# A change to a kernel

A Trainium2 kernel in Tile. Each change is traced through the code before it is run; then its result is given, and at the end why.

## The inputs

From the reference program:

~~~python
D_MODEL = 1024
BATCH = 1
SEQ = 256
DEPTH = 2
GRID_W = 64
CTX_LEN = 256
HEAD_DIM = 64
A_HEADS = (D_MODEL // HEAD_DIM) // 2
A_KV_HEADS = 2
A_WIDTH = A_HEADS * HEAD_DIM
B_HEADS = (D_MODEL // HEAD_DIM) // 2
B_WIDTH = B_HEADS * HEAD_DIM
DECAY_LORA = 64
ICLR_LORA = 64
GATE_LORA = 128
C_HEADS = D_MODEL // HEAD_DIM
C_KV_HEADS = 4
C_WIDTH = C_HEADS * HEAD_DIM
WINDOW = 128
Q_BLOCK = 128
D_FF = 2816
N_MOD = 9
ROPE_THETA = 10000.0
EPS = 1e-6
GN_EPS = 64e-5
NEG_BIG = -1e30
A_COLS = A_WIDTH + 2 * A_KV_HEADS * HEAD_DIM
A_SPLITS = (A_WIDTH, A_WIDTH + A_KV_HEADS * HEAD_DIM)
RWKV_COLS = 3 * B_WIDTH + 2 * DECAY_LORA + 2 * ICLR_LORA + GATE_LORA
RWKV_SPLITS = (B_WIDTH, 2 * B_WIDTH, 3 * B_WIDTH, 3 * B_WIDTH + 2 * DECAY_LORA,
               3 * B_WIDTH + 2 * DECAY_LORA + 2 * ICLR_LORA)
EVEN_COLS = A_COLS + RWKV_COLS
ODD_COLS = C_WIDTH + 2 * C_KV_HEADS * HEAD_DIM
ODD_SPLITS = (C_WIDTH, C_WIDTH + C_KV_HEADS * HEAD_DIM)
ATTN_QBLOCK = 128
def setup_inputs(seed=0):
    out = dict(first_inputs(seed))
    for name, value in second_inputs(seed + 1).items():
        if name != "x":
            out[name + "_2"] = value
    return out
def setup_inputs(seed=0):
    import zlib
    import numpy as np
    out = dict(_drawn_inputs(seed))
    spreads = {}
    factors = {'q_gain': 8.0,
     'k_gain': 8.0,
     'rwkv_w2': 4.206,
     'rwkv_k_k': 6.811,
     'rwkv_k_a': 4.948,
     'rwkv_gn_w': 8.0,
     'rwkv_gn_b': 8.0,
     'sink': 8.0,
     'l0_norm_2': 5.519,
     'l0_b_mod_2': 3.897,
     'l0_mla_q_norm_2': 8.0,
     'l0_mla_w_uq_2': 4.408,
     'l0_mla_kv_norm_2': 8.0,
     'l0_mlstm_conv_b_2': 64.0,
     'l0_mlstm_b_i_2': 63.922,
     'l0_mlstm_norm_2': 6.803,
     'l1_norm_2': 3.949,
     'l1_b_mod_2': 4.035,
     'l1_gla_norm_2': 8.0,
     'l1_na_rpb_2': 8.0}
    for name, (base, spread) in spreads.items():
        noise = np.random.default_rng([zlib.crc32(name.encode()), seed]).standard_normal(out[name].shape)
        drawn = base * np.exp(spread * noise) if base else spread * noise
        out[name] = __import__('jax').numpy.asarray(drawn.astype(out[name].dtype))
    for name, factor in factors.items():
        out[name] = (out[name] * factor).astype(out[name].dtype)
    return out
~~~

## The kernel

This version passes the check below. Parts that the changes do not touch are left out, as marked.

~~~python
# ... lines 1 to 4 stand in the diff
from concourse import mybir
F32 = mybir.dt.float32
F32R = mybir.dt.float32r
AF = mybir.ActivationFunctionType
ALU = mybir.AluOpType
AX = mybir.AxisListType
PSUM = bass.MemoryType.PSUM
D = 1024
KD = 8
# ... lines 14 to 16 left out
LAT = slice(0, 256)
CTX = slice(256, 512)
BOTH = slice(0, 512)
def weave(*gens):
    gens = [g if isinstance(g, tuple) else (g, 1) for g in gens]
    while gens:
        for g in list(gens):
            for _ in range(g[1]):
                try:
                    next(g[0])
# ... lines 27 to 32 stand in the diff
            return
        yield
class Net:
    def __init__(self, es, tc, ins, out):
        self.es, self.tc, self.nc = es, tc, tc.nc
# ... lines 38 to 43 left out
        self.hp = p("h", 1)
        self.rings, self.n_ring, self.turn = [(p("ring", 1, side="right"), 3, 3)], 0, {}
# ... lines 46 to 50 left out
        self.par = {}
        small, at = self.load(self.const, "small"), 0
# ... lines 53 to 58 left out
        self.X = self.res.tile([128, KD, 512], F32, name="X")
# ... lines 60 to 63 left out
        self.one = self.const.tile([128, 1], F32, name="one")
# ... lines 65 to 74 left out
        for k, src in (("a", "c_a"), ("b", "c_b")):
# ... lines 76 to 81 left out
        t = pool.tile(list(a.shape), F32, tag="c_" + name, name="c_" + name)
        self.nc.sync.dma_start(t, a)
        self.par[name] = t
        return t
    def ring(self, es, raw, split):
        self.n_ring += 1
        self.rings.append((es.enter_context(self.tc.tile_pool(name=f"ring{self.n_ring}", bufs=1, side="right")), raw, split))
# ... lines 89 to 91 left out
        pool, raw, split = self.rings[n % len(self.rings)]
# ... lines 93 to 98 left out
    def wload(self, w, r0, kt, c0, n):
        nc = self.nc
        _, raw = self.wraw(w[r0:r0 + kt * 128, c0:c0 + n].rearrange("(k p) n -> p k n", p=128), kt, n)
        hi, lo = self.wtile("wh", F32R), self.wtile("wl", F32R)
        nc.scalar.copy(hi[:, : kt * n], raw)
        nc.vector.tensor_tensor(lo[:, : kt * n], raw, hi[:, : kt * n].bitcast(F32), ALU.subtract)
        r = lambda t: t[:, : kt * n].rearrange("p (k n) -> p k n", n=n)
        return r(hi), r(lo)
    def mm3(self, ps, a, b, first, last):
        mm = self.nc.tensor.matmul
# ... lines 109 to 115 stand in the diff
            nb = min(step, ncols - b)
            wh, wl = self.wload(w, r0, kt, c0 + b, nb)
            for s in range(0, nb, 128):
                ns = min(128, nb - s)
                q = self.psa.tile([128, 512], F32, tag="a", name="ps_pr")
                for k in range(kt):
# ... lines 122 to 127 stand in the diff
        hi, lo = h
        for s, _ in segs:
            for (wh, wl), q, m, done in tiles:
                for k in range(KD):
# ... lines 132 to 138 stand in the diff
        for k0 in range(0, kt, step):
            wh, wl = self.wload(w, k0 * 128, step, c0, ncols)
            for t in toks:
                if k0 == 0:
                    q[t] = self.psa.tile([128, 512], F32, tag="a", name="ps_pt")
                sl = slice(t * 128, t * 128 + 128)
                for k in range(k0, k0 + step):
# ... lines 146 to 151 stand in the diff
        nch_all = w.shape[1] // 512
        for g in range((nch_all + 3) // 4):
# ... lines 154 to 196 left out
            for j in (2 * g, 2 * g + 1):
                if j in fixes:
                    mul, add = fixes[j]
                    v = M[:, :, j * 8:(j + 1) * 8]
                    nc.vector.tensor_scalar(v, v, float(mul), float(add), ALU.mult, ALU.add)
# ... lines 202 to 210 stand in the diff
        self.psx = p("psx", x) if x else None
    def tick(self, n=1, left=99):
        for _ in range(n):
# ... lines 214 to 223 left out
    def rstd(self, src, ngroups, ones, ntok, eps, dst, psp=None, scale=1.0):
        nc = self.nc
        nt = ntok // 128
        ps = psp("ps_ss") if psp else self.psn.tile([128, 512], F32, tag="n", name="ps_ss")
# ... lines 228 to 230 left out
        nc.scalar.activation(dst, v, AF.Sqrt, bias=eps, scale=scale)
# ... lines 232 to 234 left out
    def stats(self, X, seg, bank=None):
        nc, pool = self.nc, self.normp
        bank = bank or (lambda name: self.psn.tile([128, 512], F32, tag="n", name=name))
# ... lines 238 to 247 left out
        ps = bank("ps_nb")
# ... lines 249 to 252 left out
    def ahead(self, seg, bank=None):
        self.early[seg.start] = self.stats(self.X, seg, bank)
    def split(self, hi, lo, src, eh, el):
        nc = self.nc
        if eh == "a":
            nc.scalar.copy(hi, src)
        elif eh == "v":
            nc.vector.tensor_copy(hi, src)
        else:
            nc.gpsimd.tensor_scalar(hi, src, 1.0, None, ALU.mult)
        (nc.gpsimd if el == "p" else nc.vector).tensor_tensor(lo, src, hi.bitcast(F32), ALU.subtract)
    def modulated(self, mod, segs):
        hi, lo, post = mod
# ... lines 266 to 273 left out
        hi, lo = h[:, 0], h[:, 1]
# ... lines 275 to 279 left out
                t = self.normp.tile([128, 256], F32, tag="nt", name="nt", bufs=4)
# ... lines 281 to 290 left out
        nc, p, X = self.nc, self.normp, self.X
        g = self.par["gains"][:, 0:8]
        hi, lo, post = mod
# ... lines 294 to 304 left out
        ps = self.psn.tile([128, 512], F32, tag="n", name="ps_ss")
# ... lines 306 to 323 left out
        nc.vector.tensor_tensor(gg, g, self.M["s0"][:, 0, 8:16], ALU.mult)
# ... lines 325 to 329 left out
    def residual(self, ps, m, name, j, segs, X=None):
        X = self.X if X is None else X
        for s, i in segs:
            x = X[:, m, s]
            self.nc.vector.scalar_tensor_tensor(x, ps[:, s], self.M[name][:, i, j * 8 + m:j * 8 + m + 1], x, ALU.mult, ALU.add)
    def ffn(self, l, f, name, j, segs, ticks, before=lambda: None, tail=lambda: None):
# ... lines 336 to 406 left out
    def even_mixer(self, segs, ring):
        nc, tc = self.nc, self.tc
        w = self.i["even_w_in"]
        with ExitStack() as es:
            front = p = es.enter_context(tc.tile_pool(name="em", bufs=1))
# ... lines 412 to 429 left out
            kt, vt = (p.tile([128, 4, 512], F32, tag=n, name=n) for n in ("kt", "vt"))
# ... lines 431 to 442 left out
            with e2:
# ... lines 444 to 457 left out
                    def f(m, ps):
                        d = dst[m]
                        sq = pp.tile([128, 512], F32, tag="t", name="qsq", bufs=2)
                        nc.scalar.activation(sq, ps, AF.Square)
                        r = pp.tile([128, 4, 2], F32, tag="qr", name="qr", bufs=2)
                        self.rstd(sq, 2, self.par["head64"], 512, self.eps[:, 0:1], r)
                        raw = pp.tile([128, 512], F32, tag="t2", name="qraw", bufs=2)
                        nc.scalar.activation(raw, ps, AF.Copy, scale=gain)
                        rb = self.psx.tile([128, 512], F32, tag="x", name="ps_qr")
                        self.bcast_heads(pp, rb, r)
                        nc.vector.tensor_tensor(d, raw, rb, ALU.mult)
                        self.rope1(d[:, :256], LAT)
# ... lines 470 to 483 left out
                self.proj(h, w, 768, 512, 512, lambda m, ps: shift(m, ps, rt[:, m]))
                self.proj(h, w, 1792, 512, 512, lambda m, ps: shift(8 + m, ps, vt[:, m]))
                nc.vector.tensor_copy(kb[64:128], ka[0:64])
# ... lines 487 to 499 stand in the diff
        nt = r.shape[1]
        rb = pool.tile([128, nt, 2, 64], F32, tag=tag, name="rb", bufs=1)
        self.nc.vector.tensor_copy(rb, r.unsqueeze(3).to_broadcast([128, nt, 2, 64]))
        for t in range(nt):
            self.nc.tensor.transpose(ps[:, t * 128:(t + 1) * 128], rb[:, t].rearrange("p g e -> p (g e)"), self.ident)
    def attend(self, p, pss, pst, pso, heads, q0s, n, q, k, v, scale, out, pre=None, sink=None, ahead=2, reverse=False, ring=True):
        nc = self.nc
        nk, nq = n // 128, len(q0s) * 128
        units = [(m, par, b) for m in heads for par in range(2) for b in range(len(q0s))]
        E, PT = {}, {}
# ... lines 510 to 557 left out
                values(units[j][0])
            yield
# ... lines 560 to 566 stand in the diff
        for st, n0, nk in ((0, 0, 4), (1, 256, 2)):
            yield from self.attend(
# ... lines 569 to 573 left out
    def rwkv(self, es, er, front, rt, kt, vt, lora, kkr, E, attention, out):
        nc, tc = self.nc, self.tc
        pr, lw, mk = self.par["em_par"], self.par["em_lora"], self.par["em_mask"]
# ... lines 577 to 585 left out
        T = lambda name, shape, bufs=1: p.tile(shape, F32, tag=name, name=name, bufs=bufs)
        ARw = self.hp.tile([128, 2, 4, 16, 2, 32], F32, tag="h", name="ARw")
        spare = [self.wtile(tag, F32) for tag in ("wr", "wh", "wl") for _ in range(3)]
        BKw = [[spare[4 * d + m].rearrange("p (c a t) -> p c a t", a=2, t=32) for m in range(4)] for d in range(2)]
        ZT, ZM = spare[8][:, 256:512], spare[8][:, 512:1024].rearrange("p (x c) -> p x c", x=2)
# ... lines 591 to 595 left out
            half = pf.tile([128, 1], F32, name="half")
# ... lines 597 to 653 left out
        with ExitStack() as e2:
            pf = e2.enter_context(tc.tile_pool(name="rwf", bufs=1))
# ... lines 656 to 664 left out
        half = [slice(64 * x, 64 * x + 64) for x in range(2)]
        Q = lambda b: slice(32 * b, 32 * b + 32)
        VS = [T(f"VS{i}", [128, 2, 2, 4, 64]) for i in range(4)]
# ... lines 668 to 674 stand in the diff
                    nc.tensor.transpose(tr[:, m * 128:m * 128 + 128], vt[:, m, sl], self.ident)
                nc.scalar.copy(vt[:, :, sl], tr.rearrange("p (m f) -> p m f", m=4))
                if i:
                    yield
        def prepare(J, U):
            AR = U["AR"] = T("AR", [128, 2, 2, 2, 4, 64], 2)
            TM = U["TM"] = T("TM", [128, 2, 2, 4, 64], 2)
            Z = U["Z"] = T("Z", [128, 2, 4, 32], 2)
# ... lines 683 to 693 left out
            N = spare[8][:, 0:256].rearrange("p (d m t) -> p d m t", d=2, m=4)
            for k in range(2):
                for par in range(2):
# ... lines 697 to 706 stand in the diff
                    rw = half[1 - par]
                    nc.vector.tensor_tensor(AR[rw, par, k], Gv[k][rw], mgm[rw].unsqueeze(2).to_broadcast([64, 2, 4, 64]), ALU.mult)
                yield
            for d in range(2):
# ... lines 711 to 723 left out
                for par in range(2):
# ... lines 725 to 728 left out
                    e = (e[:, :, ::-1] if d else e).unsqueeze(3).to_broadcast([64, 4, 2, 64])
# ... lines 730 to 736 stand in the diff
                    for b in range(4):
# ... lines 738 to 759 left out
        order = [(d, m, par) for m in range(4) for par in range(2) for d in range(2)]
        def chain(J, U):
            AR, TM, Z = (U[n] for n in ("AR", "TM", "Z"))
            c = C0(J)
            for i in range(2):
# ... lines 765 to 778 left out
                for d, m, par in order:
                    b = qz(par, ks[d])
                    nc.tensor.matmul(up[Q(b), m], Z[Q(b), d, m], rs[Q(b), m], start=True, stop=True, tile_position=(32 * b, 32 * b))
                for d in range(2):
# ... lines 783 to 794 stand in the diff
                        nc.vector.tensor_tensor(Sn[rw, par], se[rw], Sv[rw], ALU.add)
# ... lines 796 to 808 left out
        def readout(sel, banks):
            flat = lambda t: t.rearrange("p m t -> p (m t)")
            like = lambda t, v: t.rearrange("p m (a t) -> p m a t", a=v.shape[2])
            banks = list(banks)
            def Q(name):
                banks.append(banks.pop(0))
                return P(banks[-1], name)
            rv, kv = sel(rt), sel(kt)
            gv = sel(lora[2].unsqueeze(1))[:, 0]
            yc = Q("ps_yc")
            nc.tensor.matmul(yc, self.par["centre"], rv, start=True, stop=True)
            sq, ycs = T("ysq", [128, 4, 128]), T("ycs", [128, 4, 128])
            nc.scalar.activation(flat(sq), yc, AF.Square)
            nc.vector.tensor_copy(flat(ycs), yc)
            yield
            r = T("yr", [128, 4, 2])
            self.rstd(flat(sq), 2, self.par["head64"], 512, self.eps[:, 1:2], r, Q)
            yield
            rb = Q("ps_yr")
            self.bcast_heads(p, rb, r, "ysq")
            nc.vector.tensor_tensor(flat(ycs), flat(ycs), rb, ALU.mult)
            b = Q("ps_g2")
            for m in range(4):
                nc.tensor.matmul(b[:, m * 128:m * 128 + 128], g2[:, m * 128:m * 128 + 128], gv, start=True, stop=True)
            yield
            for m in range(4):
                if m % 2:
                    nc.scalar.activation(ycs[:, m], ycs[:, m], AF.Identity, scale=gn_w[:, m:m + 1], bias=gn_b[:, m:m + 1])
                else:
                    nc.vector.tensor_scalar(ycs[:, m], ycs[:, m], gn_w[:, m:m + 1], gn_b[:, m:m + 1], ALU.mult, ALU.add)
            nc.vector.tensor_tensor(like(ycs, rv), like(ycs, rv), kv, ALU.add)
            nc.vector.tensor_tensor(rv, like(ycs, rv), like(b.rearrange("p (m t) -> p m t", m=4), rv), ALU.mult)
            yield
        span = lambda t0: lambda t: t[:, :, t0:t0 + 128].unsqueeze(2)
        ends = lambda t: t[:, :, 0:256].rearrange("p m (a t) -> p m a t", a=4)[:, :, 0::3]
        U = {}
        weave(turn_v(), prepare(0, U))
        for J in range(7):
# ... lines 847 to 850 left out
            weave(*g)
            U = Un
# ... lines 853 to 860 stand in the diff
        n = toks.stop - toks.start
        sw = self.psx.tile([128, 512], F32, tag="x", name="ps_sw")
        nc.tensor.matmul(sw[:, :n], self.par["swap"], d, start=True, stop=True)
        t = self.normp.tile([128, 256], F32, tag="nt", name="qsw", bufs=4)[:, :n]
# ... lines 865 to 914 left out
    def mla_mlstm(self, segs):
        nc, tc = self.nc, self.tc
        w = self.i["l0_w_in_2"]
        with ExitStack() as es:
            front = p = es.enter_context(tc.tile_pool(name="s0", bufs=1))
# ... lines 920 to 936 left out
            with ExitStack() as e2:
# ... lines 938 to 1006 left out
                mv = p.tile([128, 4, 4, 129], F32, tag="mv", name="mv")
                mo = p.tile([128, 4, 512], F32, tag="mo", name="mo")
# ... lines 1009 to 1018 left out
                self.proj(h, w, 2736, 1024, 512, lambda m, ps: nc.scalar.activation(z[m], ps, AF.Silu))
            with ExitStack() as e2:
# ... lines 1021 to 1030 stand in the diff
                pa, *ps = self.attn_pools(e2, 2, 1, 1)
                yield from attention(pa, ps)
            halves.append(out(es))
            yield from until(halves[0], "late")
        weave(first(), scan)
        weave(halves[0])
# ... lines 1037 to 1049 left out
        ps = self.psx.tile([128, 512], F32, tag="x", name="ps_rp")
        r = slice(64, 96)
        nc.tensor.matmul(ps[r, :256], self.par["perm2"][r], d[r, :256], start=True, stop=True, tile_position=(64, 64))
        t = self.normp.tile([128, 256], F32, tag="nt", name="rp", bufs=4)
# ... lines 1054 to 1060 left out
        ig, b, Gl = gt["ig"], gt["b"], gt["Gl"]
# ... lines 1062 to 1076 left out
        half = (slice(0, 32), slice(32, 64))
# ... lines 1078 to 1096 left out
        pb = self.psx.tile([128, 512], F32, tag="x", name="ps_gb")
# ... lines 1098 to 1112 left out
    def mla(self, pa, ps, q, k, va, z):
        nc = self.nc
        for st, n0, nk in ((1, 256, 2), (0, 0, 4)):
            def out(m, o):
                zs = z[m][:, st * 256:st * 256 + 256]
                nc.vector.tensor_tensor(zs, o, zs, ALU.mult)
            yield from self.attend(pa, *ps, range(4), (st * 256, st * 256 + 128), nk * 128,
                                   lambda h, q0: q[h][:, q0:q0 + 128], lambda h: k[h][:, n0:512],
                                   lambda h, j: va[:, j + (4 - nk), h * 64:h * 64 + 64], 96 ** -0.5, out)
# ... lines 1122 to 1125 left out
        psg = es.enter_context(tc.tile_pool(name="mlg", bufs=1, space=PSUM))
        psh = es.enter_context(tc.tile_pool(name="mlh", bufs=1, space=PSUM))
        self.spare = lambda name: pss.tile([128, 512], F32, tag="s", name=name)
        T = lambda name, shape, bufs=1: p.tile(shape, F32, tag=name, name=name, bufs=bufs)
# ... lines 1130 to 1176 left out
                u, sq = (self.normp.tile([128, 256], F32, tag="nt", name="u", bufs=4)[:, :128] for _ in range(2))
# ... lines 1178 to 1193 left out
    def gla_na(self, segs):
        nc, tc = self.nc, self.tc
        w = self.i["l1_w_in_2"]
        with ExitStack() as es:
            front = p = es.enter_context(tc.tile_pool(name="s1", bufs=1))
# ... lines 1199 to 1207 left out
            gq = [T(f"gq{h}", [128, 256]) for h in range(4)]
            gk = [T(f"gk{h}", [128, 512]) for h in range(4)]
            ls = [T(f"ls{h}", [128, 512]) for h in range(4)]
            gv, nv = T("gv", [128, 4, 512]), p.tile([128, 4, 512], F32, tag="nv", name="nv")
# ... lines 1212 to 1221 stand in the diff
                        for par in range(2):
                            d = dst[2 * m + par]
                            rw = slice(64 * par, 64 * par + 64)
                            nc.scalar.activation(d[0:64], ps[rw, :n], AF.Copy, scale=scale)
# ... lines 1226 to 1233 stand in the diff
                    self.mm3(ps[:64], [wh[:, kk], wl[:, kk]], [h[0][:, kk], h[1][:, kk]], kk == 0, kk == KD - 1)
# ... lines 1235 to 1250 left out
                for hd, a in enumerate(e):
                    nc.gpsimd.tensor_tensor(ls[hd], ls[hd], a, ALU.subtract)
# ... lines 1253 to 1277 stand in the diff
        def pre(s, h, b):
            sv = s[:, 0:256].rearrange("p (r c) -> p r c", r=4)
            nc.vector.tensor_tensor(sv, sv, nb[:, h, 2 - 2 * b:6 - 2 * b], ALU.add)
        def out(m, o):
            nc.vector.tensor_tensor(z[4 + m], o, z[4 + m], ALU.mult)
        yield from self.attend(pa, *ps, range(4), (0, 128), 512, lambda h, q0: nq[h // 2][rows(h), q0:q0 + 128],
                               lambda h: nk[h // 2][rows(h)], lambda h, j: nv[:, j, h * 64:h * 64 + 64], 0.125, out, pre, reverse=True)
    def gla(self, es, front, gq, gk, ls, gv, z, gain):
        nc, tc = self.nc, self.tc
        p = es.enter_context(tc.tile_pool(name="gl", bufs=1))
        psg = es.enter_context(tc.tile_pool(name="glg", bufs=3, space=PSUM))
        pso = es.enter_context(tc.tile_pool(name="glo", bufs=1, space=PSUM))
# ... lines 1290 to 1308 stand in the diff
            B = T("B", [128, 2])
# ... lines 1310 to 1317 left out
            c = T("c", [128, 256])
# ... lines 1319 to 1330 stand in the diff
                (nc.gpsimd if l % 2 else nc.vector).tensor_tensor(
                    v(D[:, l]), v(b), v(bs)[:, :, n - 1:n].to_broadcast([128, 128 // n, 2 * n]), ALU.subtract)
# ... lines 1333 to 1352 left out
            for l in range(7):
                n = 1 << l
# ... lines 1355 to 1368 stand in the diff
            nc.vector.tensor_tensor(qe, gq[h], E[:, 0], ALU.mult)
            nc.vector.tensor_scalar(qe[0:64, 128:256], qe[0:64, 128:256], B16[0:64, 0:1], None, ALU.mult)
# ... lines 1371 to 1407 stand in the diff
                self.bcast(rb[:, t * 128:(t + 1) * 128], r[:, t])
            nc.vector.tensor_tensor(z[h], raw, rb[:, :256], ALU.mult)
            yield
    def out_proj(self, name, src, w, mod, j, segs):
        nc, tc = self.nc, self.tc
        n = sum(s.stop - s.start for s, _ in segs)
        with ExitStack() as e2:
            pp = e2.enter_context(tc.tile_pool(name=name, bufs=1))
# ... lines 1416 to 1418 left out
            for m in range(8):
                self.split(oh[:, m], ol[:, m], src[m], "a" if m % 2 else "v", "p" if m % 3 == 2 else "v")
# ... lines 1421 to 1427 stand in the diff
            for k in ks:
                hi[k], lo[k] = place(k)
                self.split(hi[k], lo[k], src[k], "a" if k % 2 else "v", "v")
        def part(ks, ms, first):
            for m2 in ms[::2]:
                wh, wl = self.wload(w, ks[0] * 128, 4, m2 * 128, 256)
                for m in (m2, m2 + 1):
                    if first:
                        q[m] = self.psa.tile([128, 512], F32, tag="a", name="ps_pr")
                    sl = slice(128 * (m - m2), 128 * (m - m2) + 128)
                    for i, k in enumerate(ks):
                        self.mm3(q[m][:, :n], [wh[:, i, sl], wl[:, i, sl]], [hi[k], lo[k]], first and i == 0, not first and i == 3)
                        if i % 2:
                            yield
                    if not first:
                        self.residual(q[m], m, mod, j, segs)
# ... lines 1444 to 1452 left out
        if end == 6:
# ... lines 1454 to 1457 left out
            for s, i in segs:
                for m in (6, 7):
                    sl = slice(128 * (m - 6), 128 * (m - 6) + 128)
                    for x, k in enumerate(ks):
                        wh, wl = ws[x // 4]
                        self.mm3(q[m][:, s], [wh[:, x % 4, sl], wl[:, x % 4, sl]], [hi[k][:, s], lo[k][:, s]], x == 0, x == 7)
                    self.residual(q[m], m, mod, j, [(s, i)])
# ... lines 1465 to 1470 stand in the diff
        fs = {1: (1, 1)}
        segs = [(LAT, 0), (CTX, 1)]
        m0 = self.mod_steps("0", self.i["w_mod"][0], fx)
        def first():
# ... lines 1475 to 1480 left out
                      self.mod_steps("s0", self.i["l0_w_mod_2"], fs, "l0_norm"), self.mod_steps("s1", self.i["l1_w_mod_2"], fs, "l1_norm")]
        ahead = lambda: self.ahead(LAT)
# ... lines 1483 to 1522 left out
        dst = self.X[:, :, LAT]
# ... lines 1524 to 1533 left out
                t = self.normp.tile([128, 256], F32, tag="nt", name="nt", bufs=4)
# ... lines 1535 to 1540 left out
def layout(I):
    A = {}
    f = lambda a: np.ascontiguousarray(np.asarray(a))
    col = lambda a: np.asarray(a).reshape(-1, 128).T
# ... lines 1545 to 1564 left out
    pos = np.arange(256)
# ... lines 1566 to 1575 left out
    s_, t_ = np.arange(32)[:, None], np.arange(32)[None, :]
# ... lines 1577 to 1581 left out
    mask = np.tile(np.concatenate(tri + lev + [s_ == t_], axis=1).astype(np.float32), (4, 1)).reshape(2, 2, 32, -1)
# ... lines 1583 to 1587 left out
    p_, j_ = np.arange(128)[:, None], np.arange(128)[None, :]
# ... lines 1589 to 1622 left out
    ws = np.zeros((1024, 64), np.float32)
    for d in range(2):
# ... lines 1625 to 1632 stand in the diff
    A["na_mask"] = np.where((kc >= c0) & (kc < c0 + 16), np.float32(0), np.float32(-1e31))
    for k in ("l1_w_in_2", "l1_w_out_2", "l1_na_rpb_2", "l0_w_in_2", "l0_mla_w_uq_2", "l0_mla_w_ukv_2", "l0_w_out_2"):
        A[k] = f(I[k])
    for k in ("w_mod", "ffn_in", "ffn_out", "l0_w_mod_2", "l1_w_mod_2"):
        A[k] = f(I[k])
# ... lines 1638 to 1650 left out
~~~

## The check

Each version is built for the chip and then run in the instruction-level simulator with its race detector on. The run must end, and the outputs must be finite and agree with the reference within bounds. A version can fail by a data race, a semaphore race, a deadlock, NaN or inf, wrong values, a read of memory that it has not written, or a refusal by the build. The simulator fills memory that was never written with NaN and refuses most reads of bytes that still belong to an earlier tile. Tile gives a tile its slot at its first write; tiles of one tag take their slots in the order in which the code first writes them, while other ready work may be reordered; a deadlock over slots is found when the kernel is built.

## Change 1, to the kernel above

~~~diff
--- before.py
+++ after.py
@@ -1,4 +1,5 @@
 from contextlib import ExitStack
+from itertools import zip_longest
 import numpy as np
 import concourse.bass as bass
 import concourse.tile as tile
@@ -27,6 +28,11 @@
                 except StopIteration:
                     gens.remove(g)
                     break
+def weave_first(gen, *gens):
+    for _ in gen:
+        for g, n in gens:
+            for _ in range(n):
+                next(g, None)
 def until(gen, mark):
     for x in gen:
         if x == mark:
@@ -109,7 +115,13 @@
         mm(ps, a[0], b[0], start=first, stop=False)
         mm(ps, a[0], b[1], start=False, stop=False)
         mm(ps, a[1], b[0], start=False, stop=last)
-    def proj(self, h, w, c0, ncols, n, done, r0=0, kt=KD, tok=slice(0, 512)):
+    def proj(self, *a, **kw):
+        for _ in self.proj_steps(*a, **kw):
+            pass
+    def proj_t(self, *a, **kw):
+        for _ in self.proj_t_steps(*a, **kw):
+            pass
+    def proj_steps(self, h, w, c0, ncols, n, done, r0=0, kt=KD, tok=slice(0, 512)):
         hi, lo = h
         step = 1024 // kt // 128 * 128
         for b in range(0, ncols, step):
@@ -122,6 +134,7 @@
                     self.mm3(q[:ns, :n], [wh[:, k, s:s + ns], wl[:, k, s:s + ns]], [hi[:, k, tok], lo[:, k, tok]],
                              k == 0, k == kt - 1)
                 done((b + s) // 128, q)
+                yield
     def fetch(self, items):
         return [(self.wload(w, 0, KD, c0, 128), self.psa.tile([128, 512], F32, tag="a", name="ps_pr"), m, done) for w, c0, m, done in items]
     def heads(self, h, tiles, segs):
@@ -132,7 +145,7 @@
                     self.mm3(q[:, s], [wh[:, k], wl[:, k]], [hi[:, k, s], lo[:, k, s]], k == 0, k == KD - 1)
                 if s == segs[-1][0]:
                     done(m, q)
-    def proj_t(self, h, w, c0, ncols, toks, done, kt=KD):
+    def proj_t_steps(self, h, w, c0, ncols, toks, done, kt=KD):
         hi, lo = h
         step = min(kt, 1024 // ncols)
         q = {}
@@ -146,6 +159,8 @@
                     self.mm3(q[t][:, :ncols], [hi[:, k, sl], lo[:, k, sl]], [wh[:, k - k0], wl[:, k - k0]], k == 0, k == kt - 1)
                 if k0 + step == kt:
                     done(t, q[t])
+                if t % 2:
+                    yield
     def mod_steps(self, name, w, fixes, gain=None):
         nc = self.nc
         cs = self.cs["b" if name[0] == "s" else "a"]
@@ -202,9 +217,9 @@
                     if gain is not None:
                         nc.vector.tensor_tensor(v, v, self.par[gain].unsqueeze(1).to_broadcast([128, 2, 8]), ALU.mult)
             yield g
-    def psum(self, es, a, n=1, m=1, x=0):
+    def psum(self, es, a, n=1, m=1, x=0, side="left"):
         self.n_ring += 1
-        p = lambda name, b: es.enter_context(self.tc.tile_pool(name=f"{name}{self.n_ring}", bufs=b, space=PSUM))
+        p = lambda name, b: es.enter_context(self.tc.tile_pool(name=f"{name}{self.n_ring}", bufs=b, space=PSUM, side=side))
         self.psa = p("psa", a) if a else None
         self.psn = p("psn", n) if n else None
         self.psm = p("psm", m) if m else None
@@ -487,13 +502,10 @@
                 nc.vector.tensor_copy(kb[0:64], ka[64:128])
             ring.close()
             def out(e3, pb):
-                parts = []
-                def place(k):
-                    if k % 4 == 0:
-                        parts.append([pool.tile([128, 4, 512], F32R, tag=tag, name=f"o{n}", bufs=b)
-                                      for n, pool, tag, b in (("h", front, "kt" if k else "vt", 1), ("l", pb, "AR", 2))])
-                    return [t[:, k % 4] for t in parts[-1]]
-                return self.out_halves(e3, qt + [rt[:, m] for m in range(4)], place, range(4), self.i["even_w_out"], "0", 5, segs, lambda: self.ahead(LAT, self.spare))
+                R = lambda pool, tag, n, bufs=1: pool.tile([128, 4, n], F32R, tag=tag, name="o" + tag, bufs=bufs)
+                place = {0: lambda: (R(front, "vt", 512), R(pb, "AR", 512, 2)), 1: lambda: (R(pb, "VS0", 256), R(pb, "VS1", 256)),
+                         2: lambda: (R(front, "kt", 256), R(pb, "AR", 256, 2))}
+                return self.out_split(e3, qt + [rt[:, m] for m in range(4)], place, self.i["even_w_out"], "0", 5, lambda: self.ahead(LAT, self.spare))
             with ExitStack() as e3:
                 self.rwkv(e3, er, front, rt, kt, vt, lora, kkr, E, lambda e2: self.global_attention(*self.attn_pools(e2, 2, 2, 1), qt, ka, kb, va), out)
     def bcast_heads(self, pool, ps, r, tag="rb"):
@@ -560,7 +572,8 @@
     def attn_pools(self, es, ns, nt, no):
         self.n_ring += 1
         p = lambda name, b, **kw: es.enter_context(self.tc.tile_pool(name=f"{name}{self.n_ring}", bufs=b, **kw))
-        return p("at", 1), p("ats", ns, space=PSUM), p("att", nt, space=PSUM), p("ato", no, space=PSUM)
+        q = lambda name, b: p(name, b, space=PSUM, side="right")
+        return p("at", 1), q("ats", ns), q("att", nt), q("ato", no)
     def global_attention(self, p, pss, pst, pso, qt, ka, kb, va):
         nc = self.nc
         rows = lambda h: slice(64 * (h % 2), 64 * (h % 2) + 64)
@@ -668,7 +681,7 @@
         qz = lambda par, k: 2 * par + k
         def turn_v():
             for i, t in enumerate((2, 3, 0, 1)):
-                (nc.gpsimd if i % 2 else nc.vector).memset(VS[i], 0.0)
+                nc.vector.memset(VS[i], 0.0)
                 sl = slice(128 * t, 128 * t + 128)
                 tr = P("t" if i % 2 else "c", "ps_v")
                 for m in range(4):
@@ -697,10 +710,10 @@
                     (nc.scalar.copy if par else nc.vector.tensor_copy)(N[Q(qz(par, k))], Gv[k][Q(3 - 2 * par), :, :, 0:32])
             f = lambda t: t.rearrange("p d m t -> p (d m t)")
             def masked(l):
-                nb = T("Nb", [128, 2, 4, 32])
+                nb = T(f"N{l}", [128, 2, 4, 32])
                 nc.gpsimd.tensor_tensor(nb, N, lev[:, l].unsqueeze(2).to_broadcast([128, 2, 4, 32]), ALU.mult)
                 return nb
-            n1 = masked(0)
+            n1, *nbs = (masked(l) for l in range(3))
             nc.vector.tensor_tensor(ZM[:, 0].rearrange("p (x t) -> p x t", t=32), eye.unsqueeze(1).to_broadcast([128, 8, 32]), n1.rearrange("p d m t -> p (d m) t"), ALU.subtract)
             for k in range(2):
                 for par in range(2):
@@ -730,7 +743,7 @@
                     nc.vector.tensor_tensor(o, i0, e, ALU.mult)
                 yield
             for l in (1, 2):
-                nb = f(masked(l))
+                nb = f(nbs[l - 1])
                 WX = [P("w", "ps_w", 2) for _ in range(2)]
                 cols = [slice(128 * d, 128 * d + 128) for d in range(2)]
                 def each(d, out, lhsT, rhs):
@@ -783,12 +796,12 @@
                     for par in range(2):
                         (nc.scalar.copy if par else nc.vector.tensor_copy)(S[Q(3 - 2 * par), par, d], up[Q(qz(par, ks[d]))])
                 yield
-                for d, m, par in order:
+                for d, m, par in order if pos < 15 else ():
                     h = half[1 - par]
                     nc.tensor.matmul(Sv[half[par], d, m], TM[h, ks[d], d, m], S[h, par, d, m], start=True, stop=True, tile_position=(64 * (1 - par), 64 * par))
-                if pos:
+                if 0 < pos < 15:
                     se = T("se", [128, 2, 4, 64])
-                for par in range(2):
+                for par in range(2) if pos < 15 else ():
                     rw = half[par]
                     if pos:
                         nc.gpsimd.tensor_tensor(se[rw], S[rw, par], EC[rw, :, :, pos:pos + 1].to_broadcast([64, 2, 4, 64]), ALU.mult)
@@ -853,8 +866,10 @@
         ew.close()
         self.spare = lambda name: P("t", name)
         g = out(es, p)
-        weave(chain(7, U), readout(span(64), "t"), until(g, "late"))
-        weave(readout(ends, ("t", "c", "s0", "s1")))
+        def ending():
+            yield from zip_longest(chain(7, U), readout(span(64), "t"))
+            yield from readout(ends, ("t", "c", "s0", "s1"))
+        weave(ending(), (until(g, "late"), 2))
         weave(g)
     def rope1(self, d, toks):
         nc = self.nc
@@ -1021,10 +1036,10 @@
                 def out(e2):
                     hi, lo = ([p.tile([128, 512], F32R, tag=f"{n}{m}", name=f"o{n}{m}") for m in range(8)] for n in "qk")
                     return self.out_halves(e2, z, lambda k: (hi[k], lo[k]), range(4), self.i["l0_w_out_2"], "s0", 2, segs, lambda: self.ahead(LAT, self.spare))
-                self.beside(e2, self.mlstm(e2, front, gt["Gl"], gT, em, off, mqk, mv, mo, z, pr[:, 24:28]),
-                            lambda pa, ps: self.mla(pa, ps, q, k, va, z), out)
+                scan = self.mlstm(e2, front, gt["Gl"], gT, em, off, mqk, mv, mo, z, pr[:, 24:28])
+                next(scan)
+                self.beside(e2, scan, lambda pa, ps: self.mla(pa, ps, q, k, va, z), out)
     def beside(self, es, scan, attention, out):
-        next(scan)
         halves = []
         def first():
             with ExitStack() as e2:
@@ -1212,10 +1227,14 @@
             nq = [T(f"nq{m}", [128, 256]) for m in range(4)]
             nk = [p.tile([128, 512], F32, tag=f"nk{m}", name=f"nk{m}") for m in range(4)]
             nb = T("nb", [128, 8, 6, 64])
+            eo = es.enter_context(ExitStack())
+            self.psum(eo, 4, 0, 0, side="right")
+            psa = self.psa
             with ExitStack() as e2:
                 pp = e2.enter_context(tc.tile_pool(name="s1p", bufs=1))
                 self.ring(e2, 1, 1)
-                self.psum(e2, 5, 1, 0, 2)
+                self.psum(e2, 0, 1, 0, 3)
+                self.psa = psa
                 h = self.modulated(mod, segs)
                 def twice(dst, n, scale):
                     def done(m, ps):
@@ -1226,8 +1245,6 @@
                             nc.vector.tensor_scalar(d[64:128], ps[rw, :n], scale, None, ALU.mult)
                     return done
                 self.proj(h, w, 0, 256, 256, twice(gq, 256, 0.125), tok=LAT)
-                v = lambda t: t.rearrange("p (b q) -> p b q", b=2)
-                self.proj(h, w, 1056, 512, 256, lambda m, ps: nc.vector.tensor_copy(v(nq[m])[:, :, ::-1], v(ps[:, :256])), tok=LAT)
                 wh, wl = self.wload(self.i["l1_w_s"], 0, KD, 0, 64)
                 ps = self.psa.tile([128, 512], F32, tag="a", name="ps_ga")
                 for kk in range(KD):
@@ -1253,25 +1270,32 @@
                 self.proj(h, w, 256, 256, 512, twice(gk, 512, 1.0))
                 for b in range(2):
                     self.proj_t(h, w, 512 + 256 * b, 256, range(4), lambda t, ps: nc.scalar.copy(gv[:, t, 256 * b:256 * b + 256], ps[:, :256]))
-                self.proj(h, w, 2592, 1024, 256, lambda m, ps: nc.scalar.activation(z[m], ps[:, :256], AF.Silu), tok=LAT)
+            def rest():
                 rpb = self.i["l1_na_rpb_2"]
                 for i in range(2):
                     for hd in range(8):
                         src = bass.AP(tensor=rpb.tensor, offset=rpb.offset + hd * 465 + (4 + i) * 31 - 48, ap=[[1, 64], [31, 6], [1, 64]])
                         nc.sync.dma_start(nb[64 * i:64 * i + 64, hd], src)
+                yield from self.proj_steps(h, w, 1568, 512, 512, lambda m, ps: nc.scalar.copy(nk[m], ps))
                 nc.gpsimd.tensor_scalar(nb, nb, 8.0, None, ALU.mult)
                 nc.gpsimd.tensor_tensor(nb.rearrange("p h r c -> p (h r) c"), nb.rearrange("p h r c -> p (h r) c"),
                                         self.par["na_mask"].unsqueeze(1).to_broadcast([128, 48, 64]), ALU.add)
-                self.proj(h, w, 1568, 512, 512, lambda m, ps: nc.vector.tensor_copy(nk[m], ps))
                 for b in range(2):
-                    self.proj_t(h, w, 2080 + 256 * b, 256, range(4), lambda t, ps: nc.scalar.copy(nv[:, t, 256 * b:256 * b + 256], ps[:, :256]))
+                    yield from self.proj_t_steps(h, w, 2080 + 256 * b, 256, range(4), lambda t, ps: nc.scalar.copy(nv[:, t, 256 * b:256 * b + 256], ps[:, :256]))
+                yield from self.proj_steps(h, w, 2592, 1024, 256, lambda m, ps: nc.scalar.activation(z[m], ps[:, :256], AF.Silu), tok=LAT)
+                v = lambda t: t.rearrange("p (b q) -> p b q", b=2)
+                yield from self.proj_steps(h, w, 1056, 512, 256, lambda m, ps: nc.vector.tensor_copy(v(nq[m])[:, :, ::-1], v(ps[:, :256])), tok=LAT)
+                eo.close()
             with ExitStack() as e2:
                 def out(e2):
                     hi = p.tile([128, 8, 256], F32R, tag="nv", name="oh")
                     lo = [p.tile([128, 2, 256], F32R, tag=f"nk{m}", name=f"ol{m}") for m in range(4)]
                     return self.out_halves(e2, z, lambda k: (hi[:, k], lo[k // 2][:, k % 2]), range(4, 8),
                                            self.i["l1_w_out_2"], "s1", 2, segs[:1])
-                self.beside(e2, self.gla(e2, front, gq, gk, ls, gv, z, pr[:, 0:4]), lambda pa, ps: self.neighbours(pa, ps, nq, nk, nv, nb, z), out)
+                scan = self.gla(e2, front, gq, gk, ls, gv, z, pr[:, 0:4])
+                next(scan)
+                weave_first(rest(), (scan, 2))
+                self.beside(e2, scan, lambda pa, ps: self.neighbours(pa, ps, nq, nk, nv, nb, z), out)
     def neighbours(self, pa, ps, nq, nk, nv, nb, z):
         nc = self.nc
         rows = lambda h: slice(64 * (h % 2), 64 * (h % 2) + 64)
@@ -1290,19 +1314,18 @@
         T = lambda name, shape, bufs=1: p.tile(shape, F32, tag=name, name=name, bufs=bufs)
         half = (slice(0, 64), slice(64, 128))
         tau = 1 / 16
-        one = T("one", [128, 256])
-        nc.gpsimd.memset(one, 1.0)
+        one = self.one
         reset = T("reset", [128, 2, 128])
         nc.gpsimd.memset(reset, 1.0)
         nc.gpsimd.memset(reset[0:64, :, 0:1], 0.0)
         nc.gpsimd.memset(reset[64:128, :, 127:128], 0.0)
         reset = reset.rearrange("p k t -> p (k t)")
-        mask = self.par["l1_mask"].rearrange("p (l t) -> p l t", t=128)
-        big = self.hp.tile([128, 32, 256], F32, tag="h", name="QK")
-        Q, K = ([big[:, 8 * i + l] for l in range(7)] for i in range(2))
-        Q7, K7 = big[:, 7], big[:, 15]
-        for i in range(16):
-            nc.gpsimd.memset(big[:, i], 0.0)
+        mask = self.par["l1_mask"].rearrange("p (l t) -> p l t", t=32)
+        quad = lambda q: slice(32 * q, 32 * q + 32)
+        QK = T("QK", [128, 10, 256])
+        Q, K = ([QK[:, 5 * i + l] for l in range(5)] for i in range(2))
+        for i in range(10):
+            nc.gpsimd.memset(QK[:, i], 0.0)
         yield
         for h in range(4):
             b, bs = T("b", [128, 256]), T("bs", [128, 256])
@@ -1319,12 +1342,12 @@
             nc.gpsimd.memset(c[0:64, 255:256], 0.0)
             nc.gpsimd.memset(c[64:128, 0:1], 0.0)
             lc = ls[h][:, 256:512]
-            nc.vector.tensor_tensor_scan(c[0:64, 0:255][:, ::-1], one[0:64, 0:255], lc[0:64, 1:256][:, ::-1], 0.0, ALU.mult, ALU.add)
-            nc.vector.tensor_tensor_scan(c[64:128, 1:256], one[64:128, 0:255], lc[64:128, 0:255], 0.0, ALU.mult, ALU.add)
+            nc.vector.tensor_tensor_scan(c[0:64, 0:255][:, ::-1], one[0:64].to_broadcast([64, 255]), lc[0:64, 1:256][:, ::-1], 0.0, ALU.mult, ALU.add)
+            nc.vector.tensor_tensor_scan(c[64:128, 1:256], one[64:128].to_broadcast([64, 255]), lc[64:128, 0:255], 0.0, ALU.mult, ALU.add)
             nc.scalar.activation(c, c, AF.Exp, scale=tau)
             nc.vector.tensor_tensor(c, c, gk[h][:, 256:512], ALU.mult)
             yield
-            D = big[:, 16 + 7 * (h % 2):23 + 7 * (h % 2)]
+            D = T("D", [128, 7, 256])
             for l in range(7):
                 n = 1 << l
                 v = lambda t: t.rearrange("p (k t) -> p k t", t=2 * n)
@@ -1355,14 +1378,16 @@
                 for d in range(2):
                     v = lambda t: t[half[d]].rearrange("p (k u t) -> p k u t", u=2, t=n)
                     eq, ek = (nc.vector, nc.gpsimd) if l % 3 == 2 else (nc.vector, nc.vector)
-                    eq.tensor_tensor(v(Q[l])[:, :, 1 - d], v(gq[h])[:, :, 1 - d], v(D[:, l])[:, :, 1 - d], ALU.mult)
-                    ek.tensor_tensor(v(K[l])[:, :, d], v(gk[h][:, 0:256])[:, :, d], v(D[:, l])[:, :, d], ALU.mult)
+                    Dl = D[:, l]
+                    eq.tensor_tensor(v(Q[l] if l < 5 else Dl)[:, :, 1 - d], v(gq[h])[:, :, 1 - d], v(Dl)[:, :, 1 - d], ALU.mult)
+                    ek.tensor_tensor(v(K[l] if l < 5 else Dl)[:, :, d], v(gk[h][:, 0:256])[:, :, d], v(Dl)[:, :, d], ALU.mult)
                 if l % 2:
                     yield
+            W7 = T("W7", [128, 256])
             for d in range(2):
                 tq, tk = slice(128 * (1 - d), 128 * (1 - d) + 128), slice(128 * d, 128 * d + 128)
-                nc.vector.tensor_tensor(Q7[half[d], tq], gq[h][half[d], tq], E[half[d], 0, tq], ALU.mult)
-                nc.gpsimd.tensor_tensor(K7[half[d], tk], gk[h][half[d], tk], E[half[d], 1, tk], ALU.mult)
+                nc.vector.tensor_tensor(W7[half[d], tq], gq[h][half[d], tq], E[half[d], 0, tq], ALU.mult)
+                nc.gpsimd.tensor_tensor(W7[half[d], tk], gk[h][half[d], tk], E[half[d], 1, tk], ALU.mult)
             B16 = T("B16", [128, 2])
             nc.scalar.activation(B16, B, AF.Exp, scale=tau)
             qe = T("qe", [128, 256])
@@ -1371,37 +1396,55 @@
             nc.vector.tensor_scalar(qe[64:128, 0:128], qe[64:128, 0:128], B16[64:128, 1:2], None, ALU.mult)
             yield
             A = T("A", [128, 2, 256], 2)
-            for l in range(-1, 7):
-                s = psg.tile([128, 512], F32, tag="g", name="ps_gl")
-                sv = s[:, 0:256].rearrange("p (k t) -> p k t", k=2)
+            c_ = psg.tile([128, 512], F32, tag="g", name="ps_gl")
+            cv = c_[:, 0:320].rearrange("p (l k t) -> p l k t", l=5, k=2)
+            for l in range(-1, 4):
+                a, b_ = (gk[h], gq[h]) if l < 0 else (K[l], Q[l])
                 for t in range(2):
-                    ts = slice(t * 128, t * 128 + 128)
-                    a, b_ = (gk[h], gq[h]) if l < 0 else (K[l], Q[l])
-                    nc.tensor.matmul(sv[:, t], a[:, ts], b_[:, ts], start=True, stop=True)
-                dst = A.rearrange("p k (u t) -> p (k u) t", t=128)[:, 0::3]
-                m = mask[:, l + 1:l + 2].to_broadcast([128, 2, 128])
-                if l < 0:
-                    nc.vector.tensor_tensor(dst, sv, m, ALU.mult)
-                else:
-                    nc.vector.copy_predicated(dst, m.bitcast(mybir.dt.uint32), sv)
+                    for q in range(4):
+                        ts = slice(t * 128 + 32 * q, t * 128 + 32 * q + 32)
+                        nc.tensor.matmul(cv[quad(q), l + 1, t], a[:, ts], b_[:, ts], start=True, stop=True, tile_position=(0, 32 * q))
                 if l % 2:
                     yield
+            near = T("near", [128, 5, 2, 32])
+            nc.vector.tensor_tensor(near, cv, mask.unsqueeze(2).to_broadcast([128, 5, 2, 32]), ALU.mult)
+            Ad = T("Ad", [128, 2, 32])
+            nc.vector.tensor_reduce(Ad, near.rearrange("p l k t -> p k t l"), AX.X, ALU.add)
             s = psg.tile([128, 512], F32, tag="g", name="ps_g7")
-            sv = s[:, 0:256].rearrange("p (k t) -> p k t", k=2)
+            sv = s.rearrange("p (k t) -> p k t", k=2)
             for t in range(2):
-                nc.tensor.matmul(sv[:, t], K7[:, t * 128:t * 128 + 128], Q7[:, 128 - t * 128:256 - t * 128], start=True, stop=True)
-            nc.vector.tensor_copy(A[:, 0, 128:256], sv[:, 0])
-            nc.scalar.copy(A[:, 1, 0:128], sv[:, 1])
+                for q in range(4):
+                    ts = slice(t * 128 + 32 * q, t * 128 + 32 * q + 32)
+                    nc.tensor.matmul(sv[quad(q), t, ts], K[4][:, ts], Q[4][:, ts], start=True, stop=True, tile_position=(0, 32 * q))
+            for n in (32, 64):
+                l = 5 if n == 32 else 6
+                for t in range(2):
+                    for q in range(0, 128, 2 * n):
+                        for d in range(2):
+                            sl, tl = (slice(t * 128 + q + n * x, t * 128 + q + n * x + n) for x in (d, 1 - d))
+                            r = q + n * d
+                            nc.tensor.matmul(sv[r:r + n, t, tl], D[half[d], l, sl], D[half[d], l, tl], start=True, stop=True, tile_position=(64 * d, r))
+            for d in range(2):
+                dst = c_[:, 320:448] if d else sv[:, 0, 128:256]
+                nc.tensor.matmul(dst, W7[half[d], 128 * d:128 * d + 128], W7[half[d], 128 - 128 * d:256 - 128 * d], start=True, stop=True, tile_position=(64 * d, 0))
+            Af = A.rearrange("p k t -> p (k t)")
+            nc.scalar.copy(Af[:, 0:256], s[:, 0:256])
+            nc.scalar.copy(Af[:, 256:384], c_[:, 320:448])
+            nc.scalar.copy(Af[:, 384:512], s[:, 384:512])
+            for q in range(4):
+                dst = A.rearrange("p k (u t) -> p (k u) t", t=128)[quad(q), 0::3, quad(q)]
+                (nc.gpsimd if q % 2 else nc.vector).tensor_tensor(dst, dst, Ad[quad(q)], ALU.add)
+            yield
             o = pso.tile([128, 512], F32, tag="o", name="ps_go")
             for t in range(2):
                 nc.tensor.matmul(o[:, :256], gv[:, t, h * 128:h * 128 + 128], A[:, t], start=t == 0, stop=False)
             nc.tensor.matmul(o[:, :256], Ss, qe, start=False, stop=True)
             yield
-            sq = T("sq", [128, 256])
+            sq = T("t7", [128, 256])
             nc.scalar.activation(sq, o[:, :256], AF.Square)
             r = T("r", [128, 2, 1])
             self.rstd(sq, 1, self.par["mean1024"], 256, self.eps[:, 0:1], r, lambda n: psg.tile([128, 512], F32, tag="g", name=n), scale=8.0)
-            raw = T("raw", [128, 256])
+            raw = T("c", [128, 256])
             nc.vector.scalar_tensor_tensor(raw, o[:, :256], gain[:, h:h + 1], z[h], ALU.mult, ALU.mult)
             rb = psg.tile([128, 512], F32, tag="g", name="ps_gb")
             for t in range(2):
@@ -1421,7 +1464,7 @@
             self.proj((oh, ol), w, 0, D, n, lambda m, ps: self.residual(ps, m, mod, j, segs), tok=slice(0, n))
     def out_halves(self, es, src, place, early, w, mod, j, segs, tail=lambda: None):
         n = sum(s.stop - s.start for s, _ in segs)
-        self.psum(es, 4, 0, 0)
+        self.psum(es, 4, 0, 0, side="right")
         late = [k for k in range(KD) if k not in early]
         q, hi, lo = {}, {}, {}
         def prepare(ks):
@@ -1465,6 +1508,55 @@
                 if s == LAT:
                     tail()
                 yield
+    def out_split(self, es, src, place, w, mod, j, tail):
+        self.psum(es, 4, 0, 0)
+        hi, lo = {}, {}
+        def prepare(z, ks, toks):
+            h, l = place[z]()
+            for k in ks:
+                a, b = h[:, k % 4], l[:, k % 4]
+                self.split(a, b, src[k][:, toks], "a" if k % 2 else "v", "p" if z == 1 else "v")
+                for s in (LAT, CTX):
+                    if toks in (s, BOTH):
+                        t = s if toks == BOTH else slice(0, 256)
+                        hi[k, s.start], lo[k, s.start] = a[:, t], b[:, t]
+        def part(q, s, weights, ks, first, last):
+            for n, k in enumerate(ks):
+                self.mm3(q[:, s], weights[k], [hi[k, s.start], lo[k, s.start]], first and n == 0, last and n == len(ks) - 1)
+                if n % 2:
+                    yield
+        bank = lambda: self.psa.tile([128, 512], F32, tag="a", name="ps_pr")
+        cut = lambda t, ks, c: {k: [x[:, i, c] for x in t] for i, k in enumerate(ks)}
+        col = lambda m: slice(128 * m, 128 * m + 128)
+        tall = lambda m: cut(self.wload(w, 0, KD, 128 * m, 128), range(8), col(0))
+        lat, ctx = (LAT, 0), (CTX, 1)
+        prepare(0, range(4), BOTH)
+        yield
+        t = self.wload(w, 0, 4, 0, 256)
+        q = [bank() for _ in range(2)]
+        for m in range(2):
+            yield from part(q[m], LAT, cut(t, range(4), col(m)), range(4), True, False)
+        prepare(1, range(4, 8), CTX)
+        for m in range(5):
+            b, t = bank(), tall(m)
+            yield from part(b, CTX, t, range(8), True, True)
+            self.residual(b, m, mod, j, [ctx])
+        yield "late"
+        prepare(2, range(4, 8), LAT)
+        t = self.wload(w, 512, 4, 0, 256)
+        for m in range(2):
+            yield from part(q[m], LAT, cut(t, range(4, 8), col(m)), range(4, 8), False, True)
+            self.residual(q[m], m, mod, j, [lat])
+        rest = {}
+        for m in range(2, 8):
+            b, t = rest[m] = bank(), tall(m)
+            yield from part(b, LAT, t, range(8), True, True)
+            self.residual(b, m, mod, j, [lat])
+        tail()
+        for m in range(5, 8):
+            b, t = rest[m]
+            yield from part(b, CTX, t, range(8), True, True)
+            self.residual(b, m, mod, j, [ctx])
     def run(self, upto=99, frm=0):
         nc = self.nc
         fx = {1: (1, 1), 4: (1, 1), 7: (1, 1), 2: (0.5, 0), 8: (0.5, 0)}
@@ -1625,8 +1717,8 @@
         gw[32 * d:32 * d + 16, :, 64 * d:64 * d + 64] = np.asarray(I["l1_gla_w_gate_2"])[d].reshape(16, 4, 64)
         ws[:, 32 * d:32 * d + 16] = np.asarray(I["l1_w_in_2"])[:, 1024 + 16 * d:1040 + 16 * d]
     A["l1_gate"], A["l1_w_s"] = gw.reshape(64, 512), ws
-    m = [p_ == j_] + [((p_ >> l) != (j_ >> l)) & ((p_ >> l + 1) == (j_ >> l + 1)) for l in range(7)]
-    A["l1_mask"] = f(np.concatenate(m, axis=1).astype(np.float32))
+    m = [s_ == t_] + [((s_ >> l) != (t_ >> l)) & ((s_ >> l + 1) == (t_ >> l + 1)) for l in range(4)]
+    A["l1_mask"] = f(np.tile(np.concatenate(m, axis=1).astype(np.float32), (4, 1)))
     A["anti"] = f(np.eye(128, dtype=np.float32)[::-1])
     qc, kc = 63 - np.arange(128)[:, None] % 64, np.arange(64)[None, :]
     c0 = np.clip(qc - 8, 0, 48)
~~~

### Trace

1. Hunks in order.
   - Adds `zip_longest` and `weave_first`. `proj` and `proj_t` become wrappers over generators that yield per block.
   - `psum` and `attn_pools` get a side; the attention PSUM pools go right.
   - `even_mixer.out` uses `out_split`, with slots of tags `vt`, `kt`, `AR`, `VS0`, `VS1`.
   - rwkv: memsets on Vector; masks N0, N1, N2 made early; the state update is skipped at `pos == 15`; `ending` replaces two weaves.
   - `next(scan)` moves out of `beside`.
   - `gla_na`: four psa banks on the right in `eo`. The nk, nv, z and nq projections move to `rest()`, woven with `gla`.
   - `gla`: QK of ten planes, D single, W7, 32-wide diagonal blocks, new PSUM layout, mask of 5x32.

2. `out_split`: can its banks or weights run out? psa has 4 slots. q[0] and q[1] hold two until their residuals, and each `b` for CTX m 0..4 is released after its residual. In the last loop m=2,3,4 are released after their LAT residual, and m=5,6,7 stay live: three banks and three weight pairs, with no `wload` afterwards. Each bank's second group, CTX, starts after LAT has ended, so the bits cleared by its start do no harm.

3. Slots of `out_split`. AR is 2·2·2·4·64 = 2048 floats, matching [128,4,512]. Place 0 takes J=6's AR, place 2 takes J=7's after "late", once `weave(ending(), ...)` has drained the chain. VS0 is 2·2·4·64 = 1024 floats, matching [128,4,256]; `turn_v` pairs VS[0], VS[1] with token tiles 2 and 3, the CTX half. Chain(7)'s index of VS is left out. `kt` is read by `readout(ends)`, traced before `prepare(2, ...)`. Nothing fails in the printed lines.

4. rwkv. `n1, *nbs` gives N1 and N2 their own tags, read later as `nbs[l - 1]` for l = 1, 2; the indices agree. With `pos < 15` the skipped S belongs to the last position, after which no chain follows. `0 < pos < 15` allocates `se` exactly where the inner `if pos:` uses it. Closed.

5. PSUM count in `gla_na`: eo 4 right, e2 1+3 left, 8 in all. After e2 closes, `gla` opens glg 3 and glo 1: 4+4. `eo.close()` precedes the attention pools on the same side. The new `self.psa = psa` restores the bank pool that `psum(e2, 0, 1, 0, 3)` set to None. It fits.

6. `gla` shapes. c_[:, 0:320] is 5 levels × 2 × 32; the mask is `[s_ == t_]` plus four levels, 160 columns, tiled over 4 quadrants. Level 4 needs no mask: Q[4] and K[4] hold zeros in the opposite halves from the memset. `sv` at t=0, q=0 writes columns 0..31 of quadrant 0; t=1, q=3 writes 256+224..511 of quadrant 3. For n=32, q=0, d=0: rows 0..31, columns 32..63; d=1: rows 32..63, columns 0..31. n=64 fills the off-diagonal 64 blocks. W7 d=0 fills 128..255, d=1 fills c_[320:448]. The unwritten s[256:384] is not copied: `Af[:, 256:384]` comes from c_. Every byte read is written.

7. W7 and D. W7[half d] gets q on tq and k on tk, together 256 columns, on both halves. In D[:, 5] and D[:, 6] the query half is u = 1-d and the key half u = d, and the matmul takes `sl` at d and `tl` at 1-d. The algebra agrees. GpSimd touches only SBUF here.

8. Do row tiles collide in bank s? The last n=64 matmul (t=1, d=1) is row tile 64 into quadrants 2 and 3 of s. The next, W7 d=0, is row tile 0 into all quadrants of s, with `tile_position=(64 * d, 0)`. Both are on the tensor queue with nothing between. Starts and ends follow program order, yet the TensorE page shows tiles of different row groups running concurrently. This is a possible bank conflict if the two are of one tiling mode; whether the check models it is not shown.

9. Now the order of `rest()` against `scan`. `weave_first(rest(), (scan, 2))` runs one step of `rest`, then two steps of `gla`. Which of gla's reads are produced in `rest`? `raw` reads `z[h]`: `nc.vector.scalar_tensor_tensor(raw, o[:, :256], gain[:, h:h + 1], z[h], ...)`. The one printed producer of z is `lambda m, ps: nc.scalar.activation(z[m], ps[:, :256], AF.Silu)`, now inside `rest` after nk and nv.

10. Steps of `rest` before z[0]. nk: 512 columns, `step = 1024 // 8 // 128 * 128` = 128, four yields. nv: `step = min(8, 1024 // 256)` = 4, k0 in (0, 4), t = 1 and 3 yield: four per b, eight for two. So twelve yields come first, each followed by two steps of `scan`: 24 steps. z[0] is traced in rest's thirteenth step, before scan steps 25 and 26.

11. Steps of `scan` before head 0 reads z[0]. The bare `next(scan)` uses up the yield after the memsets. Printed yields from then to `raw`: after c, 1; the level loop at l = 1, 3, 5, 3; after qe, 1; l = -1, 1, 3, 3; after the adds on A, 1; after o, 1. That is ten, so `raw` falls in step 11 + u, with u the yields in the left-out lines 1310 to 1317 and 1333 to 1352. Safety needs 11 + u ≥ 25, so u ≥ 14.

12. Is u ≥ 14 supported? The left-out spans before `raw` are about 28 lines holding the scan for b, the copies for bs, the exponentials, and E and Ss. Their yield count is not printed. The printed style yields on odd l of a seven-trip loop, three per loop. Fourteen more than doubles the printed count. A middle case, u = 8, puts `raw` in step 19, after the ninth rest yield: `rest` is then still in nv and z[0] has no writer. The read of z[0] would precede any write of it in program order, so no dependency on the later Silu exists. The later Silu would also overwrite the gated z[0] with an ungated value, but the unwritten read comes first.

13. Other reads of `scan` from `rest`: gq, gk, ls and gv are all projected inside e2, before. Outside `rest`, nq, nk, nv and nb are read only by `neighbours`, in `beside`, after `rest` ends. z[4..7] are read only in `beside`. Only z[0..3] cross the weave.

14. Weighing. The unwritten read of z[0] is met while the program is traced, and follows unless the unseen lines hold at least fourteen yields. Pools, slots, masks and indices elsewhere agree. The forecast is a read of z[0] before anything has written it.

Verdict before the run: it reads memory that it has not written, or goes out of bounds (chance of passing: 33 in 100).

### Result

The version read memory that it had not written, or went out of bounds.

~~~text
RuntimeError: Attempt to read data for sbuf tensor z0_22606 (id: 2441) accessed memory that's potentially conflicting with
  - uh_18483 (line 365, 
~~~

## Trying a fix

Steps 9 to 12 found it: the message's `z0_22606` is likely the `z[0]` that `raw` reads; the bytes still belong to `uh_18483`, whose line is 365. The message is cut after that. Tracing the z projection first in `rest()` supplies every `z[h]` in time and keeps the weave.

~~~diff
--- before.py
+++ after.py
@@ -1277,4 +1277,5 @@
                         src = bass.AP(tensor=rpb.tensor, offset=rpb.offset + hd * 465 + (4 + i) * 31 - 48, ap=[[1, 64], [31, 6], [1, 64]])
                         nc.sync.dma_start(nb[64 * i:64 * i + 64, hd], src)
+                yield from self.proj_steps(h, w, 2592, 1024, 256, lambda m, ps: nc.scalar.activation(z[m], ps[:, :256], AF.Silu), tok=LAT)
                 yield from self.proj_steps(h, w, 1568, 512, 512, lambda m, ps: nc.scalar.copy(nk[m], ps))
                 nc.gpsimd.tensor_scalar(nb, nb, 8.0, None, ALU.mult)
@@ -1283,5 +1284,4 @@
                 for b in range(2):
                     yield from self.proj_t_steps(h, w, 2080 + 256 * b, 256, range(4), lambda t, ps: nc.scalar.copy(nv[:, t, 256 * b:256 * b + 256], ps[:, :256]))
-                yield from self.proj_steps(h, w, 2592, 1024, 256, lambda m, ps: nc.scalar.activation(z[m], ps[:, :256], AF.Silu), tok=LAT)
                 v = lambda t: t.rearrange("p (b q) -> p b q", b=2)
                 yield from self.proj_steps(h, w, 1056, 512, 256, lambda m, ps: nc.vector.tensor_copy(v(nq[m])[:, :, ::-1], v(ps[:, :256])), tok=LAT)
~~~

The projection yields once per 128 columns, so z[0] is written in the first step of `rest` and z[3] in the fourth, after only six woven steps of `scan`; ten printed yields of `scan` stand between its start and the first read of `z[h]`. The order z, nk, nv is that of the version before the change, and no tile or bank is added. What may still show is a fault hidden so far: the row tiles in bank `s`, or a left-out use of a reused tag. Chance of passing: 82 in 100.

The patched version passed the check.

The run confirms that tracing the write of each `z[h]` before the step of `scan` that reads it clears the refusal (the patched version was not run on a chip). This cures the fault: the first projection moves and the weave stays. It gives up only the later place of the z projection; nk and nv come later instead. The run does not settle the row-tile doubt over bank `s`. No other printed tile crosses the weave with its write in `rest()`.

## Why change 1 failed

Tile derives dependencies from the order in which the code is traced, so a read traced before every write of its tile waits for none of them. The version before the change traced the whole z projection before any step of `gla`.

A chip would be harmed too (not run): head 0 would be gated by leftover bytes, and the later Silu would overwrite the gated `z[0]`.

The trace in hindsight. The forecast was right, and by the real cause. Steps 9 to 12 decided it: 12 yields, 24 scan steps, and `raw` in step 11 + u all recount.

One slip, in step 12: for u = 8 it puts step 19 "after the ninth rest yield". Steps 17 and 18 follow the ninth; 19 and 20 follow the tenth. `rest` is still in nv, so the finding stands. Step 14 also says that the read is met while the program is traced; tracing only fixes the order, and by the check's rules it is the simulator that refuses such a read.

Step 12's bound on u rested on left-out lines; the failure implies that u is at most 13. Step 3 left chain(7)'s VS index unseen, and step 4 relied on the unseen definition of `pos`.

On step 8's row-tile doubt: the patched version keeps those matmuls and passed the check, which is no proof for the chip.

To carry over. When a producer becomes a generator woven with its consumer, count for each crossing tile the consumer steps traced before its first write, against the step that first reads it.
